# A change to a kernel

A Trainium2 kernel in raw Bass. Each change is traced through the code before it is run; then its result is given, and at the end why.

## The inputs

From the reference program:

~~~python
D_MODEL = 1024
BATCH = 1
SEQ = 2048
DEPTH = 1
DEC_BATCH = 8
DEC_SEQ = 1
PAST_LEN = 16384
PAGE_SIZE = 128
D_MIX = D_MODEL
W_A = D_MIX // 2
H_A = 4
DH_A = W_A // H_A
W_B = D_MIX - W_A
G_B = 4
DG_B = W_B // G_B
CHUNK_B = 128
MLSTM_CHUNK = 128
CONV_W = 4
QK_W = 2 * W_A
D_IN = QK_W + 2 * W_A + 2 * H_A + 2 * W_B
SPLIT_POINTS = (QK_W, QK_W + W_A, QK_W + 2 * W_A, QK_W + 2 * W_A + H_A, QK_W + 2 * W_A + 2 * H_A, QK_W + 2 * W_A + 2 * H_A + W_B)
N_GROUPS = 4
EXPERTS_PER_GROUP = 8
N_EXPERTS = N_GROUPS * EXPERTS_PER_GROUP
TOP_K_IN_GROUP = 2
D_FF_EXPERT = D_MODEL // 2
MOE_BLOCK = 128
PLE_DIM = 256
EPS = 1e-6
kernel_name = 'hymba_mlstm_chunkmlp_hmoe_step'
_drawn_inputs = setup_inputs
def setup_inputs(seed: int = 0) -> dict:
    key = jax.random.key(seed)
    ks = iter(jax.random.split(key, 48))
    def nrm(shape, scale):
        return scale * jax.random.normal(next(ks), shape, jnp.float32)
    def gain(shape):
        return 1.0 + nrm(shape, 0.05)
    f_bias = jnp.linspace(3.0, 6.0, H_A, dtype=jnp.float32)[None, :] + nrm((DEPTH, H_A), 0.1)
    return {
        'x_prompt': nrm((BATCH, SEQ, D_MODEL), 1.0),
        'x_sample': nrm((DEC_BATCH, DEC_SEQ, D_MODEL), 1.0),
        'state_C': nrm((DEPTH, DEC_BATCH, H_A, DH_A, DH_A), 0.3),
        'state_n': nrm((DEPTH, DEC_BATCH, H_A, DH_A), 0.3),
        'state_m': jax.random.uniform(next(ks), (DEPTH, DEC_BATCH, H_A), jnp.float32, -1.0, 2.0),
        'state_conv': nrm((DEPTH, DEC_BATCH, CONV_W - 1, QK_W), 1.0),
        'p_prompt': nrm((DEPTH, BATCH, SEQ, PLE_DIM), 1.0),
        'p_sample': nrm((DEPTH, DEC_BATCH, DEC_SEQ, PLE_DIM), 1.0),
        'norm_mix_g': gain((DEPTH, D_MODEL)),
        'w_in': nrm((DEPTH, D_MODEL, D_IN), D_MODEL ** -0.5),
        'conv_w': nrm((DEPTH, CONV_W, QK_W), CONV_W ** -0.5),
        'conv_b': nrm((DEPTH, QK_W), 0.02),
        'b_igate': nrm((DEPTH, H_A), 0.1),
        'b_fgate': f_bias,
        'hnorm_g': gain((DEPTH, W_A)),
        'vnorm_g': gain((DEPTH, W_B)),
        'w_s': nrm((DEPTH, G_B, CHUNK_B, CHUNK_B), CHUNK_B ** -0.5),
        'b_s': 1.0 + nrm((DEPTH, G_B, CHUNK_B), 0.1),
        'w_out': nrm((DEPTH, D_MIX, D_MODEL), D_MIX ** -0.5),
        'norm_ffn_g': gain((DEPTH, D_MODEL)),
        'router_g_w': nrm((DEPTH, D_MODEL, N_GROUPS), D_MODEL ** -0.5),
        'router_g_b': nrm((DEPTH, N_GROUPS), 0.01),
        'router_e_w': nrm((DEPTH, D_MODEL, N_EXPERTS), D_MODEL ** -0.5),
        'router_e_b': nrm((DEPTH, N_EXPERTS), 0.01),
        'w1': nrm((DEPTH, N_EXPERTS, D_MODEL, D_FF_EXPERT), D_MODEL ** -0.5),
        'w3': nrm((DEPTH, N_EXPERTS, D_MODEL, D_FF_EXPERT), D_MODEL ** -0.5),
        'w2': nrm((DEPTH, N_EXPERTS, D_FF_EXPERT, D_MODEL), D_FF_EXPERT ** -0.5),
        'w_ple': nrm((DEPTH, PLE_DIM, D_MODEL), PLE_DIM ** -0.5),
        'ple_norm_g': gain((DEPTH, D_MODEL)),
        'w_ple_gate': nrm((DEPTH, D_MODEL, D_MODEL), D_MODEL ** -0.5),
        'final_norm_g': gain((D_MODEL,)),
    }
def setup_inputs(seed=0):
    import zlib
    import numpy as np
    out = dict(_drawn_inputs(seed))
    spreads = {}
    factors = {'router_g_b': 8.0, 'router_e_b': 4.867}
    for name, (base, spread) in spreads.items():
        noise = np.random.default_rng([zlib.crc32(name.encode()), seed]).standard_normal(out[name].shape)
        drawn = base * np.exp(spread * noise) if base else spread * noise
        out[name] = __import__('jax').numpy.asarray(drawn.astype(out[name].dtype))
    for name, factor in factors.items():
        out[name] = (out[name] * factor).astype(out[name].dtype)
    return out
~~~

## The kernel

This version passes the check below. Parts that the changes do not touch are left out, as marked.

~~~python
from contextlib import ExitStack
import concourse.bass as bass
from concourse import mybir
F32 = mybir.dt.float32
F32R = mybir.dt.float32r
I32 = mybir.dt.int32
ALU = mybir.AluOpType
ACT = mybir.ActivationFunctionType
AX = mybir.AxisListType.X
P = 128
D = 1024
KD = D // P
SEQ = 2048
NT = SEQ // P
NS = 8
NTILE = NT + 1
# ... lines 17 to 21 left out
NG, EPG = 4, 8
NE = NG * EPG
FF = 512
KF = FF // P
CAP = SEQ + P
MAXBLK = NE + (SEQ + NS) * 2 // P
PLE = 256
KP = PLE // P
# ... lines 30 to 32 left out
PIECE = 2 * 512
PIECES = PART // PIECE
RING = 5
# ... lines 36 to 47 left out
        self.eng, self.sem, self.per = eng, sem, per_tile
# ... lines 49 to 57 left out
def program(nc, a, o):
    with ExitStack() as whole:
        def sem(name):
            return whole.enter_context(nc.semaphore(name))
        def dram(name, shape, dt=F32):
            return nc.dram_tensor(name, shape, dt, kind="Internal").ap()
        def keep(name, shape, dt=F32):
            return whole.enter_context(nc.sbuf_tensor(name, shape, dt))
        h_dram = dram("h_dram", (NTILE * P, D))
# ... lines 67 to 76 left out
        PS = [whole.enter_context(nc.psum_tensor(f"bank{i}", [P, 512], F32)) for i in range(8)]
        ident = keep("ident", [P, P])
# ... lines 79 to 90 left out
        shared = keep("shared", [P, RING * PIECE])
# ... lines 92 to 94 left out
        turn = sem("turn")
        def hold(pool, semaphore, value):
            pool.wait_ge(semaphore, value)
            pool.sem_inc(turn, 1)
        with ExitStack() as body:
            w_hi += [body.enter_context(nc.sbuf_tensor(f"w_hi{s}", [P, PART], F32R)) for s in range(2, SLOTS)]
            w_lo += [body.enter_context(nc.sbuf_tensor(f"w_lo{s}", [P, PART], F32R)) for s in range(2, SLOTS)]
            with ExitStack() as mix_scope:
                def sb(name, shape, dt=F32):
                    return mix_scope.enter_context(nc.sbuf_tensor(name, shape, dt))
# ... lines 105 to 139 left out
                W_COLS = (0, 512, C_V, C_O, C_U, C_B)
                T = [PS[0], PS[1]]
# ... lines 142 to 148 left out
                def load_piece(sp_, p):
# ... lines 150 to 152 left out
                    src = a["w_in"][0, k * P:(k + 2) * P, W_COLS[part]:W_COLS[part] + 512]
# ... lines 154 to 195 left out
                with ExitStack() as one_scope:
                    def s1(name, shape, dt=F32):
                        return one_scope.enter_context(nc.sbuf_tensor(name, shape, dt))
# ... lines 199 to 276 left out
                    def at(t, last):
                        return not isinstance(t, int) or t < last
                    with nc.Block() as block:
# ... lines 280 to 658 left out
                        def _(dve):
                            TT, TS, STT = dve.tensor_tensor, dve.tensor_scalar, dve.scalar_tensor_tensor
# ... lines 661 to 668 left out
                            def sample_gates():
# ... lines 670 to 673 left out
                                for w, (hi, lo) in enumerate((GATE_I, GATE_F)):
                                    STT(rows[:, w, 0:NS], hi[:, 0:NS], gate_b[:, w:w + 1], rows[:, 2 + w, 0:NS], ALU.add, ALU.add).then_inc(gates_in, 1)
                            def gate_rows(t, st):
# ... lines 677 to 688 left out
                                STT(rows[:, 2, :], rows[:, 1, :], -1.0, rows[:, 1, :], ALU.mult, ALU.max).then_inc(gate_abs, 1)
# ... lines 690 to 704 left out
                            def conv(t, half, st):
# ... lines 706 to 711 left out
                                for j in range(CW):
                                    for k in ks:
                                        src = qkin[:, k, j:j + P]
# ... lines 715 to 723 left out
                            def silu(t, half):
                                dve.wait_ge(qk_tanh, 2 * t + half + 1)
                                part = slice(4 * half, 4 * half + 4)
                                STT(qkT[:, part, :], th[:, :, :], 1.0, cv[:, part, :], ALU.add, ALU.mult).then_inc(qkT_ready, 1)
# ... lines 728 to 742 left out
                            def out_gate(t):
# ... lines 744 to 746 left out
                                STT(sg[:, :], og[:, :], 1.0, hng_b[:, :], ALU.add, ALU.mult).then_inc(sg_ready, 1)
# ... lines 748 to 859 left out
                        def _(pool):
                            pool.memset(ident[:, :], 0.0).then_inc(p_steps, 1)
# ... lines 862 to 865 left out
                            pool.iota(iota_i[:, :], pattern=[[-1, NE]], base=NE, channel_multiplier=0).then_inc(p_steps, 1)
# ... lines 867 to 880 left out
                            pool.tensor_scalar(ecap[:, :], iota_i[:, :], float(-CAP), float(NE * CAP), ALU.mult, ALU.add).then_inc(p_steps, 1)
                            pool.tensor_scalar(rank4[:, :], iota_i[:, NE - NG:], 1.0, None, ALU.mult).then_inc(p_steps, 1)
# ... lines 883 to 913 left out
                with ExitStack() as two_scope:
                    def s2(name, shape, dt=F32):
                        return two_scope.enter_context(nc.sbuf_tensor(name, shape, dt))
# ... lines 917 to 940 left out
                    G = lambda c, w=1: dec[:, c:c + w]
# ... lines 942 to 949 left out
                    o_raw = [sem(f"o_raw{i}") for i in range(len(by_way))]
# ... lines 951 to 957 left out
                    def out_hi(act, p):
                        act.wait_ge(o_raw[p % len(by_way)], 16 * (p // len(by_way)) + 16)
                        act.activation(piece_of(w_hi, 6 * PIECES + p), by_way[p % len(by_way)], ACT.Copy).then_inc(o_hi, 1)
# ... lines 961 to 967 left out
                    (route_steps, gv_steps, rstd_h_steps, tok_steps, rank_steps, wst_ready, xr_loaded, ha_loaded,
                     h_stored, hn_stored, v_out, u_in, vb_in, gelu_sq, gelu_w, gelu_in, gelu_tanh, gelu_ready, gv_sq, gv_rstd,
                     vn_ready, z_mm, z_used, mix_ready, mix_tp, mixT_hi_ready, mixT_lo_ready, y_mm, h_ready, h_sq, h_rstd, hn_ready, hn_tp,
                     hnT_ready, log_mm, g_neg, e_diff, e_exp, oh_ready, pos_mm, idx_ready, scattered, prep2_tp, prep2_in, o_hi, o_lo) = [
                         sem(n) for n in (
# ... lines 973 to 976 left out
                    (d_loaded, d_gate, d_act, d_mt, d_m_kept, d_state, d_c_loaded, d_c_new, d_c_kept, d_h, d_h_kept, d_tokens, d_ha, d_ha_kept,
                     d_steps, d_out, d_norm, d_c_steps) = [sem(n) for n in (
# ... lines 979 to 1006 left out
                    with nc.Block() as block:
                        @block.sync
                        def _(sp_):
                            def load_rows(u, r):
                                src = xs_rows if r == NS else x_rows[bass.ds(u * P, P), :]
                                sp_.dma_start(xr_sb[0:r, :], src).then_inc(xr_loaded, 16)
                            def load_ha(u, r):
                                sp_.dma_start(mix[0:r, 0:512], ha_dram[bass.ds(u * P, r), :]).then_inc(ha_loaded, 16)
                            def keep_hn(u, r):
                                sp_.wait_ge(hn_ready, u + 1)
                                sp_.dma_start(hn_dram[bass.ds(u * P, r), :], hn[0:r, :]).then_inc(hn_stored, 16)
                            def step(u, r, r_next, r_last):
# ... lines 1019 to 1031 left out
                                sp_.dma_start(h_dram[bass.ds(u * P, r), :], h_sb[0:r, :]).then_inc(h_stored, 16)
# ... lines 1033 to 1041 left out
                            def load_samples():
                                with nc.allow_non_contiguous_dma(reason="a few numbers per sample and head"):
                                    for c, src in enumerate((sg_dram[0], sg_dram[1], a["state_m"][0])):
                                        sp_.dma_start(G(c), spread(src.rearrange("b (h z) -> (b h) z", z=1))).then_inc(d_loaded, 16)
# ... lines 1046 to 1048 left out
                                for dst, w in ((d_q, 0), (d_k, 1)):
                                    sp_.dma_start(dst, spread(s1_dram[w].rearrange("b (h d) -> (b h) d", h=H))).then_inc(d_loaded, 16)
# ... lines 1051 to 1064 left out
                            def keep_state():
# ... lines 1066 to 1068 left out
                                with nc.allow_non_contiguous_dma(reason="32 scalars, four times"):
                                    sp_.dma_start(sm_dram.rearrange("t (w z) -> (t w) z", z=1), G(10)).then_inc(d_m_kept, 16)
# ... lines 1071 to 1079 left out
                            def load_heads():
# ... lines 1081 to 1084 left out
                                sp_.dma_start(d_g8, a["hnorm_g"][0, :].partition_broadcast(NS)).then_inc(d_tokens, 16)
# ... lines 1086 to 1099 left out
                        def _(pe):
# ... lines 1101 to 1182 left out
                            pe.transpose(PS[7][:, 0:H], bsr, ident[0:H, 0:H]).then_inc(prep2_tp, 1)
# ... lines 1184 to 1192 left out
                        def _(act):
                            def copy(out, in_):
                                return act.activation(out, in_, ACT.Copy)
                            def take_u(u, r, bank=A):
# ... lines 1197 to 1199 left out
                                copy(uv[0:r, 0, :], bank[0:r, :]).then_inc(u_in, 1)
                            def take_vb(u, r, bank=B):
                                act.wait_ge(vb_mm, u + 1)
                                copy(uv[0:r, 1, :], bank[0:r, :]).then_inc(vb_in, 1)
                            def mix_halves(u, r):
# ... lines 1205 to 1207 left out
                                for half in range(2):
                                    copy(mixT_hi[:, 4 * half:4 * half + 4, 0:r], heads(T[half])[:, :, 0:r]).then_inc(mixT_hi_ready, 1)
                            def hn_halves(u, r):
# ... lines 1211 to 1213 left out
                                for half in range(2):
                                    copy(hnT[:, 4 * half:4 * half + 4, 0:r], heads(T[half])[:, :, 0:r]).then_inc(hnT_ready, 1)
# ... lines 1216 to 1218 left out
                            def v_squares(u, r):
                                act.wait_ge(gelu_ready, u + 1)
                                for h in range(H):
                                    ins = act.activation(junk[0:r, h * P:(h + 1) * P], ge[0:r, 1, h * P:(h + 1) * P], ACT.Square,
                                                         accum_out=stat[0:r, 16 + h:17 + h])
                                ins.then_inc(gv_sq, 1)
                            def square_h(u, r):
                                act.wait_ge(h_ready, u + 1)
                                act.activation(junk[0:r, :], h_sb[0:r, :], ACT.Square, accum_out=stat[0:r, 8:9]).then_inc(h_sq, 1)
# ... lines 1228 to 1256 left out
                            copy(bst[:, :], PS[7][:, 0:H]).then_inc(prep2_in, 1)
# ... lines 1258 to 1264 left out
                            def sample_gates():
                                act.wait_ge(d_gate, 1)
                                act.activation(G(8), G(7), ACT.Exp, scale=-1.0).then_inc(d_act, 1)
                                act.wait_ge(d_act, 1)
                                act.activation(G(8), G(8), ACT.Ln, bias=1.0).then_inc(d_act, 1)
                            def sample_exps():
                                act.wait_ge(d_mt, 1)
                                act.activation(G(11, 3), G(11, 3), ACT.Exp).then_inc(d_act, 1)
# ... lines 1273 to 1281 left out
                        def _(dve):
                            TT, TS, STT = dve.tensor_tensor, dve.tensor_scalar, dve.scalar_tensor_tensor
                            def norm_h(u, r):
# ... lines 1285 to 1288 left out
                                STT(hn[0:r, :], h_sb[0:r, :], stat[0:r, 9:10], gffn_b[0:r, :], ALU.mult, ALU.mult).then_inc(hn_ready, 1)
                            def mlp_out(u, r):
# ... lines 1291 to 1296 left out
                                else:
                                    dve.wait_ge(vn_ready, u + 1)
                                    for n, (src, op) in enumerate(((vn, ALU.mult), (zz, ALU.add))):
                                        TT(zz[0:r, :, :], src[0:r, :, :], first_s[:, n, :].unsqueeze(2).to_broadcast([r, H, P]), op).then_inc(z_used, 1)
                                        dve.wait_ge(z_used, u + n + 1)
                                STT(mix[0:r, 512:], ge[0:r, 0, :], 0.5, zz[0:r, :, :].rearrange("p h n -> p (h n)"), ALU.mult, ALU.mult).then_inc(mix_ready, 1)
# ... lines 1303 to 1310 left out
                            def gelu(u, r):
                                dve.wait_ge(gelu_tanh, u + 1)
                                STT(ge[0:r, :, :], gt[0:r, :, :], 1.0, uv[0:r, :, :], ALU.add, ALU.mult).then_inc(gelu_ready, 1)
# ... lines 1314 to 1397 left out
                            def sample_c(c):
# ... lines 1399 to 1407 left out
                                STT(C, C, G(11), d_tmp, ALU.mult, ALU.add).then_inc(d_c_new, 1)
# ... lines 1409 to 1412 left out
                                if c == CHUNKS - 1:
                                    dve.wait_ge(d_norm, 1)
                                    dve.wait_ge(d_c_steps, 3 * CHUNKS)
                                    TS(d_row, d_num, G(18), None, ALU.mult).then_inc(d_h, 1)
# ... lines 1417 to 1464 left out
                            dve.tensor_tensor_scan(rt[:, 1, :], ones[:, 0:NE], rt[:, 0, :], 0.0, ALU.mult, ALU.add).then_inc(rank_steps, 1)
# ... lines 1466 to 1470 left out
                            STT(rt[:, 3, :], rt[:, 2, :], float(P), ecap[:, :], ALU.mult, ALU.subtract).then_inc(rank_steps, 1)
# ... lines 1472 to 1474 left out
                            for w in range(2):
                                TT(hot, lead[:, w, :].unsqueeze(2).to_broadcast([P, NTILE, NE]),
                                   rank32[:, :].unsqueeze(1).to_broadcast([P, NTILE, NE]), ALU.is_equal).then_inc(rank_steps, 1)
                                tl(k0 + 1)
                                TT(hot, hot, rt[:, 3, :].unsqueeze(1).to_broadcast([P, NTILE, NE]), ALU.mult).then_inc(rank_steps, 1)
# ... lines 1480 to 1483 left out
                            STT(yrow[:, :, :], rowbase[:, :, :], float(P), place[:, :, :], ALU.add, ALU.add).then_inc(rank_steps, 1)
                            tl(15)
                        @block.gpsimd
                        def _(pool):
# ... lines 1488 to 1516 left out
                            TT = lambda out, a0, a1, op: pool.tensor_tensor(out, a0, a1, op)
                            TS = lambda out, a0, s0, s1_, op0, op1=None: (pool.tensor_scalar(out, a0, s0, s1_, op0, op1) if op1 else
# ... lines 1519 to 1525 left out
                            def sample_abs():
# ... lines 1527 to 1529 left out
                                TS(G(7), G(1), G(9), None, ALU.max).then_inc(d_gate, 1)
# ... lines 1531 to 1557 left out
                            def sample_norm():
# ... lines 1559 to 1570 left out
                                TT(G(18), G(17), G(17), ALU.mult).then_inc(d_norm, 1)
                            def sample_heads():
# ... lines 1573 to 1579 left out
                                for h in range(H):
                                    do(TS(d_h8[:, h * P:(h + 1) * P], d_h8[:, h * P:(h + 1) * P], G(24 + h)[0:NS], None, ALU.mult))
# ... lines 1582 to 1596 left out
                                    between()
                            def mask_weights():
                                hold(pool, prep2_in, 1)
                                pool.affine_select(out=wst[:, :, :], in_=wsraw[:, :, :], compare_op=ALU.is_ge, fill=0.0, base=0,
                                                   pattern=[[0, H], [1, P]], channel_multiplier=-1).then_inc(wst_ready, 1)
                            gelu_squares(0, P, mask_weights)
                            tiles(step, within={0: sample_abs, 1: sample_maxima, 2: sample_state, 3: sample_norm, 13: sample_heads})(pool)
                            rstd_h(NT, NS)
                            scatter(NT - 1, P)
                            next_tokens(NT - 1)
                            scatter(NT, NS)
# ... lines 1608 to 1613 stand in the diff
                raw = [eb(f"raw{m}", [P, PART]) for m in range(PARTS - 1)] + [shared[:, 0:PART]]
                entry = eb("entry", [P, 1], I32)
                rows_in = shared[:, PART:PART + D]
                eb("space_e", [P, 120])
                x_hi = eb("x_hi", [P, KD, P], F32R)
                x_lo = eb("x_lo", [P, KD, P], F32R)
                tanh_h = eb("tanh_h", [P, FF])
                up = eb("up", [P, FF])
                hid = eb("hid", [P, FF])
                hidT_hi = eb("hidT_hi", [P, KF, P], F32R)
                hidT_lo = eb("hidT_lo", [P, KF, P], F32R)
                y_sb = eb("y_sb", [P, D])
                T, H1, H3, AT, Y = PS[0:2], PS[2], PS[3], [PS[4], PS[7]], PS[5:7]
                quarter = lambda bank: bank[:, :].rearrange("p (k n) -> p k n", k=4)
                pair_of = lambda bank: quarter(bank)[:, 0:2, :]
                raw_loaded = [[sem(f"raw_loaded{m}_{c}") for c in range(2)] for m in range(PARTS)]
                RH = PART // 2
                (entry_loaded, rows_loaded, xe_tp, xe_hi_ready, xe_lo_ready, h1_mm, h3_mm, tanh_done, up_done, hid_ready,
                 hid_tp, hidT_hi_ready, hidT_lo_ready, y0_mm, y1_mm, y_in, y_stored, spare_filled) = [sem(n) for n in (
                     "entry_loaded rows_loaded xe_tp xe_hi_ready xe_lo_ready h1_mm h3_mm tanh_done up_done hid_ready "
                     "hid_tp hidT_hi_ready hidT_lo_ready y0_mm y1_mm y_in y_stored spare_filled").split()]
                def span(eng, e):
                    first = eng.value_load(blk[0:1, 0, bass.ds(e, 1)], min_val=0, max_val=MAXBLK - 1)
                    end = eng.value_load(blk[0:1, 1, bass.ds(e, 1)], min_val=1, max_val=MAXBLK)
                    return first, end
                def count_all(eng):
                    return eng.value_load(blk[0:1, 1, NE - 1:NE], min_val=1, max_val=MAXBLK)
                def all_blocks(eng, block_of, after):
                    def expert(e, j):
                        first, end = span(eng, e)
# ... lines 1644 to 1664 left out
                def parts_before(e, m):
                    return e * PARTS + m
                with nc.Block() as block:
                    @block.sync
                    def _(sp_):
                        def load(e, m, c):
                            kc = (KF if m == 2 else KD) // 2
                            dst = raw[m][:, c * RH:(c + 1) * RH].rearrange("p (k n) -> p k n", k=kc)
                            sp_.dma_start(dst, a[("w1", "w3", "w2")[m]][0, bass.ds(e, 1), c * kc * P:(c + 1) * kc * P, :].rearrange(
                                "a (k p) n -> p (a k) n", p=P)).then_inc(raw_loaded[m][c], 16)
                        def reload(e):
                            for m in range(PARTS):
                                for c in range(2):
                                    sp_.wait_ge(lo_ready, 2 * parts_before(e - 1, m) + c + 1)
                                    load(e, m, c)
                        for m in range(PARTS):
                            for c in range(2):
                                load(0, m, c)
                        reload(1)
                        reload(2)
                        total = count_all(sp_)
                        with sp_.Fori(total + 1, MAXBLK + 2) as i:
                            sp_.dma_start(y_dram[bass.ds(i * P, P), :], hn_dram[0:P, :]).then_inc(spare_filled, 16)
                        with sp_.Fori(0, total) as i:
                            sp_.sem_inc(spare_filled, 16)
                        with sp_.Fori(3, NE) as e:
                            reload(e)
                        for n in range(2):
                            for c in range(2):
                                sp_.wait_ge(lo_ready, 2 * parts_before(NE - 1, n) + c + 1)
# ... lines 1695 to 1700 stand in the diff
                        def gather(i, at):
                            at = at if isinstance(at, int) else nc.s_assert_within(at, 0, NE * CAP - P)
                            pool.dma_start(entry[:, :], list_dram[bass.ds(at, P), :]).then_inc(entry_loaded, 16)
                            hold(pool, entry_loaded, 16 * i + 16)
                            hold(pool, xe_tp, i + 1)
                            pool.indirect_dma_start(out=rows_in[:, :], out_offset=None, in_=hn_dram[0:NT * P + NS, :],
                                                    in_offset=bass.IndirectOffsetOnAxis(ap=entry[:, 0:1], axis=0)
                                                    ).then_inc(rows_loaded, 16)
                            hold(pool, rows_loaded, 16 * i + 16)
                        def block_of(i, e, j, first):
                            gather(i, e * CAP + (i - first) * P)
# ... lines 1712 to 1715 left out
                    def _(pe):
                        def transposes(i):
                            pe.wait_ge(rows_loaded, 16 * i + 16)
                            for k in range(KD):
                                ins = pe.transpose(T[k // 4][:, (k % 4) * P:(k % 4 + 1) * P], rows_in[:, k * P:(k + 1) * P], ident[:, :])
                            ins.then_inc(xe_tp, 1)
                        def block_of(i, e, j, first):
                            pe.wait_ge(xe_lo_ready, 2 * i + 2)
                            for m, (bank, done) in enumerate(((H1, h1_mm), (H3, h3_mm))):
                                pe.wait_ge(lo_ready, 2 * parts_before(e, m) + 2)
                                wh, wl = w_up(w_hi, j, m), w_up(w_lo, j, m)
                                for k in range(KD):
                                    pe.matmul(bank[:, :], x_hi[:, k, :], wh[:, k, :], start=(k == 0), stop=False)
                                    pe.matmul(bank[:, :], x_hi[:, k, :], wl[:, k, :], start=False, stop=False)
                                    ins = pe.matmul(bank[:, :], x_lo[:, k, :], wh[:, k, :], start=False, stop=(k == KD - 1))
# ... lines 1731 to 1737 left out
                            pe.wait_ge(lo_ready, 2 * parts_before(e, 2) + 2)
# ... lines 1739 to 1758 left out
                    def _(act):
                        def copy(out, in_):
                            return act.activation(out, in_, ACT.Copy)
                        def x_halves(i):
                            act.wait_ge(xe_tp, i + 2)
                            for n in range(2):
                                copy(x_hi[:, 4 * n:4 * n + 4, :], quarter(T[n])).then_inc(xe_hi_ready, 1)
# ... lines 1766 to 1770 left out
                        def y_out(i):
# ... lines 1772 to 1776 left out
                            act.dma_start(y_dram[bass.ds(i * P, P), :], y_sb[:, :]).then_inc(y_stored, 16)
# ... lines 1778 to 1799 left out
                        act.sem_inc(turn, 1)
                    @block.vector
                    def _(dve):
                        STT = dve.scalar_tensor_tensor
# ... lines 1804 to 1808 left out
                        def split(e, j, m):
                            for c in range(2):
                                cols = slice(c * PART // 2, (c + 1) * PART // 2)
                                dve.wait_ge(hi_ready, 2 * parts_before(e, m) + c + 1)
                                dve.tensor_tensor(w_lo[slot(j, m)][:, cols], raw[m][:, cols], w_hi[slot(j, m)][:, cols].bitcast(F32),
                                                  ALU.subtract).then_inc(lo_ready, 1)
                        def block_of(i, e, j, first):
                            dve.wait_ge(tanh_done, i + 1)
                            STT(up[:, :], tanh_h[:, :], 1.0, H1[:, :], ALU.add, ALU.mult).then_inc(up_done, 1)
                            dve.wait_ge(up_done, i + 1)
                            dve.wait_ge(h3_mm, i + 1)
                            for n in range(2):
                                cols = slice(n * 256, (n + 1) * 256)
                                STT(hid[:, cols], up[:, cols], 0.5, H3[:, cols], ALU.mult, ALU.mult).then_inc(hid_ready, 1)
# ... lines 1823 to 1827 left out
                        def after(e, j, end):
                            for part in parts_ahead(e, j):
                                split(*part)
                        split(0, 0, 0)
                        x_halves(0)
                        for part in ((0, 0, 1), (0, 0, 2), (1, 1, 0)):
                            split(*part)
                        all_blocks(dve, block_of, after)
        with ExitStack() as late:
            def sb(name, shape, dt=F32):
                return late.enter_context(nc.sbuf_tensor(name, shape, dt))
# ... lines 1839 to 1850 stand in the diff
            hT_hi = [sb(f"hT_hi{b}", [P, KD, P], F32R) for b in range(2)]
            hT_lo = [sb(f"hT_lo{b}", [P, KD, P], F32R) for b in range(2)]
            hs = sb("hs", [P, 4 * D])
            h2 = [hs[:, b * D:(b + 1) * D] for b in range(2)]
            h3 = hs[:, 2 * D:3 * D]
            outb = hs[:, 3 * D:4 * D]
            hx = sb("hx", [P, 4 * D])
            tg = hx[:, 0:D]
            emb = hx[:, 2 * D:3 * D]
            junk3 = hx[:, 3 * D:4 * D]
            hz = sb("hz", [P, 544])
# ... lines 1862 to 1870 stand in the diff
            def half(ap, n, r=P):
# ... lines 1872 to 1907 stand in the diff
                def _(pool):
                    def gather(t, b, r):
                        pool.tensor_copy(yi[b][0:r, :], yrow[0:r, :, bass.ds(t, 1)].rearrange("p w a -> p (w a)")).then_inc(yi_ready, 1)
                        hold(pool, yi_ready, t + 1)
                        for w, dst in enumerate((y1[b], y2[b])):
                            pool.indirect_dma_start(out=dst[0:r, :], out_offset=None, in_=y_dram,
                                                    in_offset=bass.IndirectOffsetOnAxis(ap=yi[b][0:r, w:w + 1], axis=0)
                                                    ).then_inc(yg_sem[b], 16)
                    def tile(t, turn, b, r, r1, r2):
                        if r2:
                            hold(pool, h2_ready, t + 1)
                            gather(t + 2, b, r2)
                        hold(pool, ple_sq, 2 * t + 2)
                        pool.tensor_tensor(st3[0:r, 2:3], st3[0:r, 0:1], st3[0:r, 1:2], ALU.add).then_inc(pl_steps, 1)
                        hold(pool, pl_steps, 3 * t + 1)
                        pool.tensor_scalar(st3[0:r, 2:3], st3[0:r, 2:3], 1.0 / D, EPS, ALU.mult, ALU.add).then_inc(pl_steps, 1)
                        hold(pool, pl_steps, 3 * t + 2)
                        pool.tensor_tensor(st3[0:r, 2:3], st3[0:r, 2:3], neghalf[0:r, 0:1], ALU.pow).then_inc(pl_steps, 1)
                        hold(pool, pl_steps, 3 * t + 3)
                        pool.tensor_scalar(st3[0:r, 3:4], st3[0:r, 2:3], 0.5, None, ALU.mult).then_inc(ple_rstd, 1)
                        hold(pool, h3_sq, t + 1)
                        pool.tensor_scalar(st3[0:r, 5:6], st3[0:r, 4:5], 1.0 / D, EPS, ALU.mult, ALU.add).then_inc(p3_steps, 1)
# ... lines 1930 to 1956 stand in the diff
                                                    stop=(k == KD - 1 and p == 2))
# ... lines 1958 to 1980 stand in the diff
                            if n == 0 and r1:
                                hT_half(t + 1, 1 - b, r1)
# ... lines 1983 to 1995 stand in the diff
                        dve.wait_ge(h2_part, t + 1)
                        STT(h2[b][0:r, :], y2[b][0:r, :], w(1), h2[b][0:r, :], ALU.mult, ALU.add).then_inc(h2_ready, 1)
                    def hT_half(t, b, r):
                        quarter = lambda bank: bank[:, :].rearrange("p (k n) -> p k n", k=4)[:, :, 0:r]
                        for n in range(2):
                            dve.wait_ge(hT_hi_ready, 2 * t + n + 1)
                            dve.tensor_tensor(hT_lo[b][:, 4 * n:4 * n + 4, 0:r], quarter(T[n]), hT_hi[b][:, 4 * n:4 * n + 4, 0:r].bitcast(F32),
                                              ALU.subtract).then_inc(hT_lo_ready, 1)
# ... lines 2004 to 2010 stand in the diff
                        dve.wait_ge(ple_rstd, t + 1)
                        STT(emb[0:r, :], emb[0:r, :], st3[0:r, 3:4], pleg_b[0:r, :], ALU.mult, ALU.mult).then_inc(em2, 1)
                        dve.wait_ge(em2, t + 1)
                        dve.tensor_tensor(h3[0:r, :], h2[b][0:r, :], emb[0:r, :], ALU.add).then_inc(h3_ready, 1)
                        if r2:
                            dve.wait_ge(h3_ready, t + 1)
                            combine(t + 2, turn + 1, b, r2)
                        dve.wait_ge(h3_rstd, t + 1)
                        if not isinstance(t, int) or t > 0:
                            dve.wait_ge(out_stored, 16 * t)
                        STT(outb[0:r, :], h3[0:r, :], st3[0:r, 6:7], fing_b[0:r, :], ALU.mult, ALU.mult).then_inc(out_ready, 1)
                    dve.sem_inc(em1, 2)
# ... lines 2023 to 2029 stand in the diff
        "w_in", "conv_w", "conv_b", "b_igate", "b_fgate", "hnorm_g", "vnorm_g", "w_s", "b_s", "w_out", "norm_ffn_g",
        "router_g_w", "router_g_b", "router_e_w", "router_e_b", "w1", "w3", "w2", "w_ple", "ple_norm_g", "w_ple_gate",
        "final_norm_g"]
_OUTS = [("y_p", (1, SEQ, D)), ("y_s", (NS, 1, D)), ("C_p", (1, 1, H, P, P)), ("n_p", (1, 1, H, P)), ("m_p", (1, 1, H)),
         ("conv_p", (1, 1, CW - 1, QK)), ("C_s", (1, NS, H, P, P)), ("n_s", (1, NS, H, P)), ("m_s", (1, NS, H)),
         ("conv_s", (1, NS, CW - 1, QK)), ("v_s", (1, NS, 1, 512))]
def kernel(**inputs):
    import numpy as np
    import concourse.bacc as bacc
    from concourse.bass_utils import run_bass_kernel_spmd
    nc = bacc.Bacc("TRN2", target_bir_lowering=False, num_devices=1, dynamic_dma_scratch_size=12288)
# ... lines 2041 to 2050 left out
~~~

## The check

Each version is built for the chip and then run in the instruction-level simulator with its race detector on. The run must end, and the outputs must be finite and agree with the reference within bounds. A version can fail by a data race, a semaphore race, a deadlock, NaN or inf, wrong values, a read of memory that it has not written, or a refusal by the build. The simulator fills memory that was never written with NaN and refuses most reads of bytes that still belong to an earlier tile.

## Change 1, to the kernel above

~~~diff
--- before.py
+++ after.py
@@ -1608,6 +1608,13 @@
                             hold(pool, scattered, 32 * NTILE)
             hi_ready = sem("hi_ready")
             lo_ready = sem("lo_ready")
+            late_loaded = sem("late_loaded")
+            pp_sem = [sem(f"pp_loaded{b}") for b in range(2)]
+            w_ple = shared[:, 0:KP * D].rearrange("p (k n) -> p k n", k=KP)
+            pleg_b = shared[:, 2 * D:3 * D]
+            p_in = [shared[:, 3 * D + b * PLE:3 * D + (b + 1) * PLE] for b in range(2)]
+            fing_b = shared[:, 4 * D:5 * D]
+            p_rows = a["p_prompt"][0].rearrange("b s d -> (b s) d")
             with ExitStack() as expert_scope:
                 def eb(name, shape, dt=F32):
                     return expert_scope.enter_context(nc.sbuf_tensor(name, shape, dt))
@@ -1695,6 +1702,11 @@
                                 sp_.dma_start(raw[n][:, c * RH:(c + 1) * RH].rearrange("p (k n) -> p k n", k=KD // 2),
                                               a["w_ple_gate"][0, c * D // 2:(c + 1) * D // 2, n * 512:(n + 1) * 512].rearrange("(k p) n -> p k n", p=P)
                                               ).then_inc(raw_loaded[n][c], 16)
+                        sp_.wait_ge(lo_ready, 2 * parts_before(NE - 1, 2) + 2)
+                        sp_.dma_start(w_ple, a["w_ple"][0].rearrange("(k p) n -> p k n", p=P)).then_inc(late_loaded, 16)
+                        sp_.dma_start(pleg_b, a["ple_norm_g"][0, :].partition_broadcast(P)).then_inc(late_loaded, 16)
+                        for b in range(2):
+                            sp_.dma_start(p_in[b], p_rows[b * P:(b + 1) * P, :]).then_inc(pp_sem[b], 16)
                         sp_.wait_ge(spare_filled, (MAXBLK + 1) * 16)
                     @block.gpsimd
                     def _(pool):
@@ -1839,12 +1851,9 @@
             h_in = [sb(f"h_in{b}", [P, D]) for b in range(2)]
             y1 = [sb(f"y1_{b}", [P, D]) for b in range(2)]
             y2 = [sb(f"y2_{b}", [P, D]) for b in range(2)]
-            p_in = [sb(f"p_in{b}", [P, PLE]) for b in range(2)]
+            pre = sb("pre", [P, D])
             yi = [sb(f"yi{b}", [P, 2], I32) for b in range(2)]
-            w_ple = sb("w_ple", [P, KP, D])
-            pleg_b = sb("pleg_b", [P, D])
-            fing_b = sb("fing_b", [P, D])
-            late_loaded = sem("late_loaded")
+            gain_loaded = sem("gain_loaded")
             PG_PARTS = NE * PARTS + 2
             pg_hi, pg_lo = [[bank[n][:, :].rearrange("p (k n) -> p k n", k=KD) for n in range(2)] for bank in (w_hi, w_lo)]
             sb("space_3", [P, 112])
@@ -1862,9 +1871,9 @@
             pT = [hz[:, b * PLE:(b + 1) * PLE].rearrange("p (k n) -> p k n", k=KP) for b in range(2)]
             st3 = hz[:, 512:544]
             T, PT, L, G = PS[0:2], PS[2], PS[3:5], PS[5:7]
-            (yi_ready, h2_part, h2_ready, tp3, hT_hi_ready, hT_lo_ready, pT_ready, ple_mm, gate_mm, ple_sq, gate_tanh,
+            (ptp, pre_ready, yi_ready, h2_part, h2_ready, tp3, hT_hi_ready, hT_lo_ready, pT_ready, ple_mm, gate_mm, ple_sq, gate_tanh,
              ple_rstd, em1, em2, h3_ready, h3_sq, h3_rstd, out_ready, out_stored, pl_steps, p3_steps) = [sem(n) for n in (
-                "yi_ready h2_part h2_ready tp3 hT_hi_ready hT_lo_ready pT_ready ple_mm gate_mm ple_sq gate_tanh "
+                "ptp pre_ready yi_ready h2_part h2_ready tp3 hT_hi_ready hT_lo_ready pT_ready ple_mm gate_mm ple_sq gate_tanh "
                 "ple_rstd em1 em2 h3_ready h3_sq h3_rstd out_ready out_stored pl_steps p3_steps").split()]
             hp_sem = [sem(f"hp_loaded{b}") for b in range(2)]
             yg_sem = [sem(f"y_gathered{b}") for b in range(2)]
@@ -1872,36 +1881,39 @@
                 return ap[0:r, n * 512:(n + 1) * 512]
             def tiles(tile):
                 def loop(eng):
-                    with eng.Fori(0, NT // 2 - 1) as pair:
+                    for b in range(2):
+                        tile(b, 0, b, P, P, P)
+                    with eng.Fori(1, NT // 2 - 1) as pair:
                         for b in range(2):
                             tile(pair * 2 + b, pair, b, P, P, P)
                     tile(NT - 2, NT // 2 - 1, 0, P, P, NS)
                     tile(NT - 1, NT // 2 - 1, 1, P, NS, 0)
                     tile(NT, NT // 2, 0, NS, 0, 0)
                 return loop
+            def early(t):
+                return isinstance(t, int) and t == 1
             with nc.Block() as block:
-                p_rows = a["p_prompt"][0].rearrange("b s d -> (b s) d")
                 y_out = o["y_p"].rearrange("b s d -> (b s) d")
                 @block.sync
                 def _(sp_):
+                    def load_h(t, b, r):
+                        sp_.dma_start(h_in[b][0:r, :], h_dram[bass.ds(t * P, r), :]).then_inc(hp_sem[b], 16)
                     def load(t, b, r):
-                        sp_.dma_start(h_in[b][0:r, :], h_dram[bass.ds(t * P, r), :]).then_inc(hp_sem[b], 16)
+                        load_h(t, b, r)
                         src = p_rows[bass.ds(t * P, P), :] if r == P else a["p_sample"][0].rearrange("b s d -> (b s) d")
-                        sp_.dma_start(p_in[b][0:r, :], src).then_inc(hp_sem[b], 16)
+                        sp_.dma_start(p_in[b][0:r, :], src).then_inc(pp_sem[b], 16)
                     def tile(t, turn, b, r, r1, r2):
                         if r2:
                             sp_.wait_ge(h2_ready, t + 1)
-                            sp_.wait_ge(tp3, t + 1)
+                            sp_.wait_ge(ptp, t + 1)
                             load(t + 2, b, r2)
                         sp_.wait_ge(out_ready, t + 1)
                         dst = y_out[bass.ds(t * P, P), :] if r == P else o["y_s"].rearrange("b s d -> (b s) d")
                         sp_.dma_start(dst, outb[0:r, :]).then_inc(out_stored, 16)
-                    load(0, 0, P)
-                    for dst, src in ((w_ple[:, :, :], a["w_ple"][0].rearrange("(k p) n -> p k n", p=P)),
-                                     (pleg_b[:, :], a["ple_norm_g"][0, :].partition_broadcast(P)),
-                                     (fing_b[:, :], a["final_norm_g"].partition_broadcast(P))):
-                        sp_.dma_start(dst, src).then_inc(late_loaded, 16)
-                    load(1, 1, P)
+                    load_h(0, 0, P)
+                    sp_.wait_ge(yg_sem[0], 32)
+                    load_h(1, 1, P)
+                    sp_.dma_start(fing_b, a["final_norm_g"].partition_broadcast(P)).then_inc(gain_loaded, 16)
                     tiles(tile)(sp_)
                     sp_.wait_ge(out_stored, 16 * NTILE)
                 @block.gpsimd
@@ -1930,27 +1942,39 @@
                         hold(pool, p3_steps, t + 1)
                         pool.tensor_tensor(st3[0:r, 6:7], st3[0:r, 5:6], neghalf[0:r, 0:1], ALU.pow).then_inc(h3_rstd, 1)
                     gather(0, 0, P)
+                    hold(pool, yg_sem[0], 32)
                     gather(1, 1, P)
                     tiles(tile)(pool)
                 @block.tensor
                 def _(pe):
+                    def p_transposes(t, turn, b, r, bank=PT):
+                        pe.wait_ge(pp_sem[b], 16 * turn + 16)
+                        for k in range(KP):
+                            ins = pe.transpose(bank[:, k * P:k * P + r], p_in[b][0:r, k * P:(k + 1) * P], ident[0:r, 0:r])
+                        ins.then_inc(ptp, 1)
                     def transposes(t, b, r):
                         pe.wait_ge(h2_ready, t + 1)
                         for k in range(KD):
-                            pe.transpose(T[k // 4][:, (k % 4) * P:(k % 4) * P + r], h2[b][0:r, k * P:(k + 1) * P], ident[0:r, 0:r])
-                        for k in range(KP):
-                            ins = pe.transpose(PT[:, k * P:k * P + r], p_in[b][0:r, k * P:(k + 1) * P], ident[0:r, 0:r])
+                            ins = pe.transpose(T[k // 4][:, (k % 4) * P:(k % 4) * P + r], h2[b][0:r, k * P:(k + 1) * P], ident[0:r, 0:r])
                         ins.then_inc(tp3, 1)
-                    def tile(t, turn, b, r, r1, r2):
+                    def embed(t, b, r, banks):
                         pe.wait_ge(pT_ready, t + 1)
                         for n in range(2):
-                            pe.wait_ge(em1, 2 * t + 1 + n)
+                            if not early(t):
+                                pe.wait_ge(em1, 2 * t + 1 + n)
                             for k in range(KP):
-                                ins = pe.matmul(L[n][0:r, :], pT[b][:, k, 0:r], half(w_ple[:, k, :], n), start=(k == 0), stop=(k == KP - 1))
+                                ins = pe.matmul(banks[n][0:r, :], pT[b][:, k, 0:r], half(w_ple[:, k, :], n), start=(k == 0), stop=(k == KP - 1))
                         ins.then_inc(ple_mm, 1)
+                    def tile(t, turn, b, r, r1, r2):
+                        if not isinstance(t, int) or t > 1:
+                            embed(t, b, r, L)
                         pe.wait_ge(hT_lo_ready, 2 * t + 2)
                         pe.wait_ge(lo_ready, 2 * PG_PARTS)
+                        if isinstance(t, int) and t == 0:
+                            pe.wait_ge(pre_ready, 2)
                         for n in range(2):
+                            if early(t):
+                                pe.wait_ge(gate_tanh, n + 1)
                             for k in range(KD):
                                 for p, (x, w) in enumerate(((hT_hi, pg_hi), (hT_hi, pg_lo), (hT_lo, pg_hi))):
                                     ins = pe.matmul(G[n][:, :], x[b][:, k, :], w[n][:, k, :], start=(k == 0 and p == 0),
@@ -1958,23 +1982,37 @@
                             ins.then_inc(gate_mm, 1)
                             if n == 0 and r1:
                                 transposes(t + 1, 1 - b, r1)
+                                if not isinstance(t, int) or t > 0:
+                                    p_transposes(t + 1, turn + b, 1 - b, r1)
+                    for b in range(2):
+                        p_transposes(b, 0, b, P, (PT, PS[7])[b])
+                    pe.wait_ge(late_loaded, 32)
+                    embed(0, 0, P, L)
+                    embed(1, 1, P, G)
                     transposes(0, 0, P)
-                    pe.wait_ge(late_loaded, 48)
                     tiles(tile)(pe)
                 @block.scalar
                 def _(act):
+                    def pT_copy(t, b, r, bank=PT):
+                        act.wait_ge(ptp, t + 1)
+                        src = bank[:, 0:PLE].rearrange("p (k n) -> p k n", k=KP)
+                        act.activation(pT[b][:, :, 0:r], src[:, :, 0:r], ACT.Copy).then_inc(pT_ready, 1)
                     def hT_half(t, b, r):
                         quarter = lambda bank: bank[:, :].rearrange("p (k n) -> p k n", k=4)[:, :, 0:r]
+                        if not isinstance(t, int) or t > 1:
+                            pT_copy(t, b, r)
                         act.wait_ge(tp3, t + 1)
-                        act.activation(pT[b][:, :, 0:r], quarter(PT)[:, 0:KP, :], ACT.Copy).then_inc(pT_ready, 1)
                         for n in range(2):
                             act.activation(hT_hi[b][:, 4 * n:4 * n + 4, 0:r], quarter(T[n]), ACT.Copy).then_inc(hT_hi_ready, 1)
                     def tile(t, turn, b, r, r1, r2):
                         act.wait_ge(ple_mm, t + 1)
                         if not isinstance(t, int) or t > 0:
                             act.wait_ge(h3_sq, t)
-                        act.activation(half(junk3, 0, r), L[0][0:r, :], ACT.Square, accum_out=st3[0:r, 0:1]).then_inc(ple_sq, 1)
-                        act.activation(half(junk3, 1, r), L[1][0:r, :], ACT.Square, accum_out=st3[0:r, 1:2]).then_inc(ple_sq, 1)
+                        for n in range(2):
+                            if early(t):
+                                act.wait_ge(pre_ready, n + 1)
+                            act.activation(half(junk3, n, r), half(pre, n) if early(t) else L[n][0:r, :], ACT.Square,
+                                           accum_out=st3[0:r, n:n + 1]).then_inc(ple_sq, 1)
                         for n in range(2):
                             act.wait_ge(gate_mm, 2 * t + n + 1)
                             act.activation(half(tg, n, r), G[n][0:r, :], ACT.Tanh, scale=0.5).then_inc(gate_tanh, 1)
@@ -1983,13 +2021,18 @@
                         act.wait_ge(h3_ready, t + 1)
                         act.wait_ge(ple_sq, 2 * t + 2)
                         act.activation(junk3[0:r, :], h3[0:r, :], ACT.Square, accum_out=st3[0:r, 4:5]).then_inc(h3_sq, 1)
+                    for b in range(2):
+                        pT_copy(b, b, P, (PT, PS[7])[b])
+                    act.wait_ge(ple_mm, 2)
+                    for n in range(2):
+                        act.activation(half(pre, n), G[n][:, :], ACT.Copy).then_inc(pre_ready, 1)
                     hT_half(0, 0, P)
                     tiles(tile)(act)
                 @block.vector
                 def _(dve):
                     STT = dve.scalar_tensor_tensor
                     def combine(t, turn, b, r):
-                        dve.wait_ge(hp_sem[b], 32 * turn + 32)
+                        dve.wait_ge(hp_sem[b], 16 * turn + 16)
                         dve.wait_ge(yg_sem[b], 32 * turn + 32)
                         w = lambda n: wtok[0:r, n, bass.ds(t, 1)]
                         STT(h2[b][0:r, :], y1[b][0:r, :], w(0), h_in[b][0:r, :], ALU.mult, ALU.add).then_inc(h2_part, 1)
@@ -2004,7 +2047,7 @@
                     def tile(t, turn, b, r, r1, r2):
                         for n in range(2):
                             dve.wait_ge(gate_tanh, 2 * t + n + 1)
-                            STT(half(emb, n, r), half(tg, n, r), 1.0, L[n][0:r, :], ALU.add, ALU.mult).then_inc(em1, 1)
+                            STT(half(emb, n, r), half(tg, n, r), 1.0, half(pre, n) if early(t) else L[n][0:r, :], ALU.add, ALU.mult).then_inc(em1, 1)
                             if n == 0 and r1:
                                 hT_half(t + 1, 1 - b, r1)
                         dve.wait_ge(em1, 2 * t + 4)
@@ -2023,7 +2066,8 @@
                     combine(0, 0, 0, P)
                     hT_half(0, 0, P)
                     combine(1, 0, 1, P)
-                    dve.wait_ge(late_loaded, 48)
+                    dve.wait_ge(late_loaded, 32)
+                    dve.wait_ge(gain_loaded, 16)
                     tiles(tile)(dve)
     return nc
 _INS = ["x_prompt", "x_sample", "state_C", "state_n", "state_m", "state_conv", "p_prompt", "p_sample", "norm_mix_g",
~~~

### Trace

1. The diff, hunk by hunk.
- 1608: creates `late_loaded` and `pp_sem[0..1]` before the expert scope. `w_ple`, `pleg_b`, `p_in` and `fing_b` become views of `shared`, and `p_rows` moves up.
- 1695: SP, at the end of the expert block, loads `w_ple`, `pleg_b` and both `p_in`.
- 1839: drops the old buffers and adds `pre` [P, 1024] and `gain_loaded`.
- 1862: adds `ptp` and `pre_ready`.
- 1872: peels tiles 0 and 1, adds `early`, splits `load`, replaces `tp3` by `ptp` on SP, and reorders the first loads.
- 1930: Pool holds on `yg_sem[0]` before gather 1. PE gets `p_transposes` and `embed`, the latter with chosen banks.
- 1958: PE prologue over PS[7], L and G. ACT gets `pT_copy` and fills `pre`.
- 1983 to 2023: `hp_sem` is counted by 16. DVE reads `pre` at tile 1 and waits `late_loaded` 32 and `gain_loaded` 16.

2. Placement in `shared`. Its width is `RING * PIECE` = 5 x 1024 = 5120 columns. `w_ple` takes 0..2047, `pleg_b` 2048..3071, `p_in` 3072..3583 and `fing_b` 4096..5119. All fit and are disjoint. `raw[2]` is `shared[:, 0:PART]` and `rows_in` is `shared[:, PART:PART + D]`. `w2` has KF x 1024 = 4096 columns, so PART is 4096. The first three views lie in `raw[2]`, and `fing_b` is exactly `rows_in`.

3. Can the early loads overwrite `raw[2]` while it is read? SP waits `lo_ready` at 2 x (31 x 3 + 2) + 2 = 192. DVE's `split` of (31, 2) gives the 191st and 192nd increments, each after reading `raw[m][:, cols]` and after `hi_ready`, which follows ACT's read. Both readers are done at 192. The gate parts 96 and 97 use `raw[0]` and `raw[1]`, and take the count to 2 x `PG_PARTS` = 196. SP issues their loads before this wait, so it waits on nothing that waits on it.

4. `fing_b` is loaded in the late block, after the expert block has ended. The Pool's gathers into `rows_in` are each held by `rows_loaded`, and PE's last read is in the earlier block. `shared` comes from `keep`, so it outlives both scopes.

5. Do the loads left in flight at the block's end have a wait? PE waits `late_loaded` 32 before `embed`, which is both DMAs complete. It waits `pp_sem[b]` 16 before each transpose. DVE waits 32 and then `gain_loaded` 16 before using the gains. Since the Trainium skill's DMA page says only the full increment shows landed data, these full counts are needed, and they are the ones used.

6. Space: 2048 + 8192 + 4096 + 4096 = 18432 bytes leave each partition and 4096 come in, so the late scope shrinks. Five more semaphores than before are made; the full list is not printed, so no total can be formed.

7. Prologue on PE. Transpose 0 goes to PS[2] and 1 to PS[7]; `T`, `PT`, `L`, `G` cover PS[0] to PS[6], so PS[7] has no other late user. `ptp` reaches 2. `embed(0)` waits `pT_ready` 1 and `em1` 1 and 2, and DVE starts with `dve.sem_inc(em1, 2)`. `embed(1)` skips `em1` and writes G, and `ple_mm` becomes 2. ACT copies both pT, waits `ple_mm` 2, copies G into `pre`, then waits `tp3` 1. PE reaches `transposes(0)` after the embeds and needs `h2_ready` 1 from `combine(0)`, which needs only `load_h(0)` and gather 0. No cycle.

8. The reordered starts. SP waits `yg_sem[0]` 32 before `load_h(1)`, and Pool holds on the same before gather 1. Gather 0 depends on neither. Can gather 2's increments meet these waits early? Pool issues it only after its own hold at 32, so the first 32 come from gather 0 alone.

9. G reuse, where a removed wait could hurt. Formerly `em1` in the embedding part of each tile also proved that Tanh of tile t-1 had read G. Tile 0: PE waits `pre_ready` 2, so both copies from G are complete. Tile 1 has no embed; PE waits `gate_tanh` n + 1, which is 1 for G[0] and 2 for G[1], the two Tanhs of tile 0. Tile 2: `embed` waits `em1` 5 and 6; the count is 2 + 2 + 2 = 6 after tile 1, and DVE's increments there follow `gate_tanh` 3 and 4. Closed for all three.

10. L reuse. Tile 0's values are read by ACT's Square and DVE's `STT`. The next write is `embed(2)` behind `em1` 5, after both. Tile t of the loop waits 2t + 1, from t = 3 on the read of L[0] in tile t-1. Last tile: 33 and 34, with 2 + 32 = 34.

11. `pre`: ACT's Squares at tile 1 wait `pre_ready` 1 and 2. DVE does not wait on it by name. Does an edge exist? Its read follows `gate_tanh` 3, raised by an ACT instruction after those waits, and ScalarE is strict FIFO. The edge exists, and `pre` is never rewritten.

12. PT and pT. In tile t, `p_transposes(t + 1)` overwrites PT after `embed(t)` waited `pT_ready` t + 1, so the copy from PT is complete. At tile 1 the embed is skipped, but PE already waited `pT_ready` 1 and 2 in the prologue. `pT_copy(t + 1)` overwrites the pT that `embed(t - 1)` read; ACT's tile begins with `ple_mm` t + 1, so at tile 1 the count 2 covers `embed(0)`. The call of `hT_half` inside ACT's tile is left out of the diff, but it is inside that tile, after the wait.

13. Counts by trip. Tile 0 skips `p_transposes(1)`. Tile 1 calls turn 0 + 1, buffer 0: `pp_sem[0]` 32, load 2 being its second. Tile 2: turn 1, buffer 1: 32. Tile 3: turn 2, buffer 0: 48. Tile 14: turn 7, buffer 1: 128, eight loads. Tile 15: turn 8, buffer 0: 144, nine loads including the 8-row sample one. `ptp` equals t + 1 throughout. `hT_half(1)` skips `pT_copy`, and `hT_half(2)` has an int 2 and does copy.

14. `p_in[b]` is reloaded after `ptp` t + 1, so its transpose has finished. `h_in[b]` is reloaded after `h2_ready` t + 1. `hp_sem` now gets one 16 per tile, and `combine` waits 16 x turn + 16: 16, 32, up to 144 at tile 16. These agree.

15. Does the peeled flow hang? SP tile 0 issues load 2 before waiting `out_ready` 1. PE's tile 1 needs `h2_ready` 3 from DVE tile 0, which needs `gate_tanh` 2 from ACT tile 0, behind `gate_mm` 2 from PE tile 0. Load 3 follows `out_ready` 1, and PE needs it only in tile 2. `Fori(1, 7)` covers tiles 2 to 13; 14, 15 and 16 follow. All advance.

16. Values and operands. `pT_copy` takes columns k x 128 to k x 128 + r, as written by the transposes. The F32 matmuls keep 512 columns in one bank, each started afresh with `start=(k == 0)`. Tile 1 uses the same product through an exact F32 copy.

17. Weighing: no fault was found. The riskiest new accesses are the DMAs into `raw[2]`, closed by the wait for 192, and the early use of G, closed by `pre_ready` 2 and the tile-1 `gate_tanh` waits. The remaining doubt is the unprinted semaphore total and names. The forecast is a pass.

Verdict before the run: it passes the check (chance of passing: 88 in 100).

### Result

The version passed the check. It also gave the right result on a Trainium2 chip.

## Why change 1 passed

A near version failed with a data race:

~~~text
PsumBankConflict: PSUM bank conflict (core 0): Activation READ(bank2) and the earlier PE WRITE(bank2) both use PSUM bank 2, partitions 0-31, and nothing orders them: the earlier instruction is PE instruction #8938 and engine Activation is only synchronized with PE instructions through #8936.
Prior Instruction I-9548 :  PE Matmult out=[dt.float32@bank2_set+384:[[512, 128], [1, 128]]] in=[dt.float32@ident_set:[[128, 128], [1, 128]], dt.float32@shared_set+3456:[[5120, 128], [1, 128]]] start_tensor_calc=True stop_tensor_calc=True is_transpose=True tile_size=(128, 128) tile_position=(0, 0)  update:S[ptp]++1
[cut]
~~~

From that version to this one:

~~~diff
--- before.py
+++ after.py
@@ -1948,8 +1948,8 @@
                 @block.tensor
                 def _(pe):
-                    def p_transposes(t, turn, b, r, at=0):
+                    def p_transposes(t, turn, b, r, bank=PT):
                         pe.wait_ge(pp_sem[b], 16 * turn + 16)
                         for k in range(KP):
-                            ins = pe.transpose(PT[:, at + k * P:at + k * P + r], p_in[b][0:r, k * P:(k + 1) * P], ident[0:r, 0:r])
+                            ins = pe.transpose(bank[:, k * P:k * P + r], p_in[b][0:r, k * P:(k + 1) * P], ident[0:r, 0:r])
                         ins.then_inc(ptp, 1)
                     def transposes(t, b, r):
@@ -1986,5 +1986,5 @@
                                     p_transposes(t + 1, turn + b, 1 - b, r1)
                     for b in range(2):
-                        p_transposes(b, 0, b, P, b * PLE)
+                        p_transposes(b, 0, b, P, (PT, PS[7])[b])
                     pe.wait_ge(late_loaded, 32)
                     embed(0, 0, P, L)
@@ -1994,7 +1994,7 @@
                 @block.scalar
                 def _(act):
-                    def pT_copy(t, b, r, at=0):
+                    def pT_copy(t, b, r, bank=PT):
                         act.wait_ge(ptp, t + 1)
-                        src = PT[:, at:at + PLE].rearrange("p (k n) -> p k n", k=KP)
+                        src = bank[:, 0:PLE].rearrange("p (k n) -> p k n", k=KP)
                         act.activation(pT[b][:, :, 0:r], src[:, :, 0:r], ACT.Copy).then_inc(pT_ready, 1)
                     def hT_half(t, b, r):
@@ -2023,5 +2023,5 @@
                         act.activation(junk3[0:r, :], h3[0:r, :], ACT.Square, accum_out=st3[0:r, 4:5]).then_inc(h3_sq, 1)
                     for b in range(2):
-                        pT_copy(b, b, P, b * PLE)
+                        pT_copy(b, b, P, (PT, PS[7])[b])
                     act.wait_ge(ple_mm, 2)
                     for n in range(2):
~~~

The riskiest place is the prologue, where PE transposes both `p_in` buffers with no wait on ACT between them. `pT_copy(0, ...)` waits only for `ptp` 1, so it can read while the second pair of transposes writes. The choice `(PT, PS[7])[b]`, made alike in the PE and ACT calls, puts those transposes in bank 7 and leaves bank 2 to the first copy.

The near version put both in `PT`, the second at `b * PLE` = column 256. Its message shows a PE write at `bank2_set+384`, which is 256 + 128 for k = 1, from `shared_set+3456`, which is 3072 + 256 + 128 in `p_in[1]`. Activation was synchronized only through #8936 while the write was #8938. The ACT reader is likely the copy for b = 0.

The deciding rule is in the message and in the Trainium skill's PSUM page: two engines on one bank and quadrant conflict even at disjoint columns. The page gives a collision error and wrong read data on a chip; the near version on a chip is not run.

Inside the tiles `PT` is safe to rewrite because `embed` waits `pT_ready` t + 1 first. At tile 1, which skips `embed`, the prologue already waited for 1 and 2.

The trace in hindsight. The forecast was right. Step 7 holds the deciding fact, "Transpose 0 goes to PS[2] and 1 to PS[7]", and step 12 closes the later reuse of `PT`. Step 7 uses the split only to show that PS[7] has no other late user. It never asks what a shared bank would do while ACT copies, and step 17 ranks `raw[2]` and G as the risks, so the real one is closed by a fact without its reason.

The recount agrees: 192 and 196 for `lo_ready`, 18432 bytes, `em1` 34, `pp_sem` 128 and 144.

Step 12 rests partly on the call of `hT_half` in ACT's tile, which the diff's hunks skip and the printed kernel shows. The pass settles step 17's doubt about the semaphore total and names.

To carry over. When a prologue issues two tiles' PE transposes back to back and another engine copies each out after its own count, check that the second goes to another PSUM bank or waits for the first copy; disjoint columns of one bank do not separate the engines.
